# A change to a kernel

A Trainium2 kernel in Tile. Each change is traced through the code before it is run; then its result is given, and at the end why.

## The inputs

From the reference program:

~~~python
D_MODEL = 1024
BATCH = 1
SEQ = 256
DEPTH = 2
CTX_LEN = 256
GRID_W = 64
NORM_EPS = 1e-6
N_BRANCH = 3
N_MOD = 6
BRANCH_DIM = D_MODEL // 2
SGU_GROUP_DIM = 128
SGU_GROUPS = BRANCH_DIM // SGU_GROUP_DIM
SGU_DIM = SGU_GROUPS * SGU_GROUP_DIM
SGU_CHUNK = 128
NA_HEAD_DIM = 64
NA_HEADS = BRANCH_DIM // NA_HEAD_DIM
NA_DIM = NA_HEADS * NA_HEAD_DIM
NA_WIN_ROWS = 8
NA_WIN_COLS = 16
ROPE_THETA = 10000.0
NEG_INF = -1e30
HY_DIM = BRANCH_DIM
HY_ORDER = 2
HY_EMB = 33
HY_FILTER_HIDDEN = 64
HY_SHORT_CONV = 3
HY_FAST_DECAY_PCT = 0.3
HY_SLOW_DECAY_PCT = 1.5
HY_DECAY_TARGET = 1e-2
D_FF = 128 * ((8 * D_MODEL + 3 * 128 - 1) // (3 * 128))
FFN_CONV = 3
OFF_SGU = 0
OFF_QKV = OFF_SGU + 2 * SGU_DIM
OFF_HY = OFF_QKV + 3 * NA_DIM
OFF_GATE = OFF_HY + (HY_ORDER + 1) * HY_DIM
IN_COLS = OFF_GATE + N_BRANCH * D_MODEL
kernel_name = 'hybrid_diffusion_trunk'
_first_inputs = setup_inputs
_narrow_inputs = setup_inputs
~~~

The reference program's inputs, by name, type and shape:

~~~text
x: float32 [1, 256, 1024]
c: float32 [1, 1024]
ctx: float32 [1, 256, 1024]
c_ctx: float32 [1024]
ada_w: float32 [2, 1024, 6144]
ada_b: float32 [2, 6144]
norm1_g: float32 [2, 1024]
norm2_g: float32 [2, 1024]
w_in: float32 [2, 1024, 7168]
sgu_norm_g: float32 [2, 512]
sgu_w: float32 [2, 4, 128, 128]
sgu_b: float32 [2, 4, 128]
na_rpb: float32 [2, 8, 15, 31]
hy_conv_w: float32 [2, 3, 1536]
hy_conv_b: float32 [2, 1536]
hy_filt_w1: float32 [2, 33, 64]
hy_filt_b1: float32 [2, 64]
hy_filt_w2: float32 [2, 64, 64]
hy_filt_b2: float32 [2, 64]
hy_filt_w3: float32 [2, 64, 2048]
hy_sin_freq: float32 [2, 64]
hy_skip: float32 [2, 2, 512]
w_branch: float32 [2, 3, 512, 1024]
w_out: float32 [2, 1024, 1024]
ffn_w_up: float32 [2, 1024, 5632]
ffn_conv_w: float32 [2, 3, 2816]
ffn_conv_b: float32 [2, 2816]
ffn_w_down: float32 [2, 2816, 1024]
final_norm_g: float32 [1024]
~~~

## The kernel

This version passes the check below. Parts that the changes do not touch are left out, as marked.

~~~python
from collections import deque
from contextlib import ExitStack
import numpy as np
import concourse.bass as bass
import concourse.tile as tile
from concourse import mybir
from concourse.masks import make_identity
from concourse._compat import with_exitstack
F32 = mybir.dt.float32
F32R = mybir.dt.float32r
BF16 = mybir.dt.bfloat16
AF = mybir.ActivationFunctionType
ALU = mybir.AluOpType
AX = mybir.AxisListType
PSUM = bass.MemoryType.PSUM
D = 1024
KD = 8
L = 256
DEPTH = 2
IN_COLS = 7168
D_FF = 2816
KF = 22
HD = 64
NH = 8
EPS = 1e-6
NEG = -1e30
TWO_PI = 2.0 * np.pi
# ... lines 28 to 30 left out
MAGIC = 12582912.0
PI_IN = 3.1415925
P_CC = 0
P_AB = P_CC + 16
P_N1 = P_AB + 96
P_N2 = P_N1 + 16
P_NF = P_N2 + 16
P_HW = P_NF + 8
P_HB = P_HW + 72
P_FW = P_HB + 24
P_FB = P_FW + 132
P_F = P_FB + 44
P_W1 = P_F + 6
P_W2 = P_W1 + 128
P_END = P_W2 + 128
K_FWD = 0
K_INV = K_FWD + 512
K_COS = K_INV + 512
K_SIN = K_COS + 256
K_POS = K_SIN + 256
K_END = K_POS + 256
# ... lines 52 to 81 left out
def trunk_kernel(ctx: ExitStack, tc: tile.TileContext, A: dict, out: bass.AP):
    nc = tc.nc
    mm, act, vec, pool = nc.tensor.matmul, nc.scalar.activation, nc.vector, nc.gpsimd
    cst = ctx.enter_context(tc.tile_pool(name="cst", bufs=1))
    wraw = ctx.enter_context(tc.tile_pool(name="wraw", bufs=RAWB + 1))
    unit = ctx.enter_context(tc.tile_pool(name="unit", bufs=NU))
    small = ctx.enter_context(tc.tile_pool(name="small", bufs=4))
    psm = ctx.enter_context(tc.tile_pool(name="psm", bufs=4, space=PSUM))
    pss = ctx.enter_context(tc.tile_pool(name="pss", bufs=4, space=PSUM))
    ctx.enter_context(tc.manual_schedule())
    def U(name, dt=F32, n=512):
        return unit.tile([128, n], dt, tag="u", name=name)
    def fm(name, n, T, dt=F32):
        if T == 512:
            return [U(name, dt) for _ in range(n)]
        r = []
        for _ in range((n + 1) // 2):
            u = U(name, dt)
            r += [u[:, 0:256], u[:, 256:512]]
        return r[:n]
    def load_x():
        for k in range(KD):
            xT[k] = U("xT")
            nc.sync.dma_start(out=xT[k], in_=xsrc[k])
    def SP(name="sp"):
        return pss.tile([128, 512], F32, tag="s", name=name)
    xT = [None] * KD
    prm = cst.tile([128, P_END], F32, name="prm")
    kst = cst.tile([128, K_END], F32, name="kst")
    ident = cst.tile([128, 128], F32, name="ident")
    ones = cst.tile([128, 128], F32, name="ones")
    epsd = cst.tile([128, 1], F32, name="epsd")
    warm = cst.tile([128, 1], F32, name="warm")
    hs = cst.tile([128, 256], F32R, name="hs")
    scb = [cst.tile([128, D], F32, name=f"scb{m}") for m in range(2)]
    scc = cst.tile([128, KD, 32], F32, name="scc")
    mod = [cst.tile([128, 48, 2], F32, name=f"mod{l}") for l in range(DEPTH)]
    gs = [cst.tile([128, 2, KD, 2], F32, name=f"gs{l}") for l in range(DEPTH)]
# ... lines 120 to 124 left out
    vec.memset(epsd, EPS)
    vec.memset(scc, 0.0)
    side = deque()
    def pump(n=1):
        for _ in range(n):
            if not side:
                return
            try:
                next(side[0])
            except StopIteration:
                side.popleft()
    def drain(g):
        while g in side:
            try:
                next(g)
            except StopIteration:
                side.remove(g)
    def start(g):
        side.append(g)
        return g
    def split(src, hi, lo):
        nc.scalar.copy(hi, src)
        vec.tensor_tensor(out=lo, in0=src, in1=hi, op=ALU.subtract)
    stages = []
    def step(g):
        try:
            next(g)
            return True
        except StopIteration:
            return False
    def evacuate(g):
        if g is not None and step(g):
            stages.append(g)
    def advance():
        stages[:] = [g for g in stages if step(g)]
    def flush():
        while stages:
            advance()
    ctl = {}
    items = []
    def dense(src, kt, ncols, use, kind="m"):
        items.append((kind, src, kt, ncols, use))
    def cuts(kind, kt, ncols):
        if kind == "m":
            return [[(k, min(k + 4, kt), c, c + 128) for k in range(0, kt, 4)] for c in range(0, ncols, 128)]
        return [[(k, k + 2, 0, ncols) for k in range(0, kt, 2)]]
    def native(src, use):
        items.append(("n", src, 0, 0, use))
    def call(f, wait=True):
        items.append(("c", None, wait, 0, f))
    def run_items():
        loads = [i for i, it in enumerate(items) if it[0] not in "cn"]
        nats = [i for i, it in enumerate(items) if it[0] == "n"]
        raw, parts, spl, last = {}, [], {}, {}
        st = {"load": 0, "hi": 0, "lo": 0}
        for n, i in enumerate(loads):
            for j, ps in enumerate(cuts(*items[i][0:1], *items[i][2:4])):
                parts += [(n, i, q) for q in ps]
                last[i, j] = len(parts)
        def load_to(n):
            while st["load"] < min(n, len(loads)):
                i = loads[st["load"]]
                kind, src, kt, ncols, _ = items[i]
                t = wraw.tile([128, 2048], F32, tag="w", name="w")
                v = t[:, 0:kt * ncols].rearrange("p (k n) -> p k n", k=kt)
                nc.sync.dma_start(out=v, in_=src)
                raw[i] = v
                st["load"] += 1
        def part(n):
            ln, i, (k0, k1, c0, c1) = parts[n]
            return (U("wp", F32R)[:, 0:(k1 - k0) * (c1 - c0)].rearrange("p (k n) -> p k n", k=k1 - k0),
                    raw[i][:, k0:k1, c0:c1])
        def hi_to(n):
            while st["hi"] < min(n, len(parts)):
                load_to(parts[st["hi"]][0] + 1)
                h, src = part(st["hi"])
                nc.scalar.copy(h, src)
                spl[st["hi"]] = [h]
                st["hi"] += 1
        def lo_to(n):
            while st["lo"] < min(n, len(parts)):
                l_, src = part(st["lo"])
                vec.tensor_tensor(out=l_, in0=src, in1=spl[st["lo"]][0], op=ALU.subtract)
                spl[st["lo"]].append(l_)
                st["lo"] += 1
        def prime(n):
            hi_to(ctl["at"] + n)
            lo_to(ctl["at"] + n)
        def load_native():
            if nats:
                i = nats.pop(0)
                raw[i] = wraw.tile([128, 2048], F32, tag="w", name="wn")
                nc.sync.dma_start(out=raw[i], in_=items[i][1])
        ctl.update(due=0, at=0, ahead=AHEAD[0], load=load_to, prime=prime)
        pos = 0
        for i, it in enumerate(items):
            if it[0] == "c":
                if it[2]:
                    flush()
                it[4]()
                continue
            if it[0] == "n":
                if i not in raw:
                    load_native()
                it[4](raw.pop(i))
                load_native()
                continue
            load_to(pos + RAWB + (not nats))
            qs = cuts(it[0], it[2], it[3])
            def piece(j, more=True, i=i, qs=qs):
                n = last[i, j]
                ahead = ctl["ahead"] if more else 0
                hi_to(n + ahead + (2 if more else 0))
                advance()
                lo_to(n + ahead)
                ctl["at"] = n
                W = []
                for m, (k0, k1, c0, c1) in enumerate(qs[j]):
                    h, l_ = spl.pop(n - len(qs[j]) + m)
                    W += [(h[:, k], l_[:, k]) for k in range(k1 - k0)]
                return W
            it[4](piece)
            pos += 1
    def mm_k(outs, W, R, k, s0, s1, n):
        rh, rl = R[0][k][:, s0:s1], R[1][k][:, s0:s1]
        if len(outs) == 1:
            (o,), (wh, wl) = outs, W[0][k]
            mm(o, lhsT=wh, rhs=rl, start=(k == 0), stop=False)
            mm(o, lhsT=wh, rhs=rh, start=False, stop=False)
            mm(o, lhsT=wl, rhs=rh, start=False, stop=(k == n - 1))
            return
        for o, w in zip(outs, W):
            mm(o, lhsT=w[k][0], rhs=rh, start=(k == 0), stop=False)
            mm(o, lhsT=w[k][1], rhs=rh, start=False, stop=False)
        for o, w in zip(outs, W):
            mm(o, lhsT=w[k][0], rhs=rl, start=False, stop=(k == n - 1))
    def fm_run(tiles, R, s0, s1, mid=None):
        n = len(R[0])
        ps = [psm.tile([128, 512], F32, tag="m", name="mm") for _ in tiles]
        for k in range(n):
            mm_k([p[:, 0:s1 - s0] for p in ps], [W for W, _, _ in tiles], R, k, s0, s1, n)
        if mid:
            mid()
        for (_, evac, m), p in zip(tiles, ps):
            evacuate(evac(m, p, s0, s1))
            ctl["due"] += ctl["pace"][(s1 - s0) // 256 - 1 if n > 4 else 3]
            pump(int(ctl["due"]))
            ctl["due"] %= 1
    def fm_chunk(R, segs, evac, nm=2):
        def use(piece):
            for m in range(nm):
                W = piece(m)
                for (s0, s1) in segs:
                    fm_run([(W, evac, m)], R, s0, s1)
        return use
    def fm_edge(R, segs, evac, nm, st, total, hooks, pair=False):
        def use(piece):
            m = 0
            while m < nm:
                step_ = 2 if pair and not st else 1
                ts = [(piece(m + i, i == 0), evac, m + i) for i in range(step_)]
                m += step_
                st.extend(ts)
                fm_run(ts, R, *segs[0], hooks.get((len(st) - 1, "mid")))
                if hooks.get((0, len(st) - 1)):
                    hooks[0, len(st) - 1]()
            if len(st) < total:
                return
            if len(segs) == 2:
                for i in range(total):
                    advance()
                    fm_run([st[i]], R, *segs[1])
                    st[i] = None
                    if hooks.get((1, i)):
                        hooks[1, i]()
            st.clear()
        return use
    def silu_c():
        act(out=scc[:, :, 0:2], in_=prm[:, P_CC:P_CC + 16].rearrange("p (k m) -> p k m", m=2), func=AF.Silu)
    def ada(l, ch, k):
        src = A["ada_w"][l, k * 128:(k + 1) * 128, ch * 2048:(ch + 1) * 2048]
        def use(w):
            if k == 0:
                ada.ps = psm.tile([128, 512], F32, tag="m", name="ada")
            ps = ada.ps
            v = w.rearrange("p (t j i) -> p j t i", j=4, i=32)
            for j in range(4):
                mm(ps[32 * j:32 * j + 32, :], lhsT=scc[:, k, :], rhs=v[:, j], start=(k == 0), stop=(k == KD - 1),
                   tile_position=(0, 32 * j))
            if k == KD - 1:
                ada_evac(l, ch, ps)
            pump()
        native(src, use)
    def spread_c():
        for m in range(2):
            pool.dma_start(out=scb[m], in_=A["cc"][m:m + 1, :].to_broadcast([128, D]))
            act(out=scb[m], in_=scb[m], func=AF.Silu)
    def ada_f(l, ch, k, rows):
        def use(w):
            if ch == k == 0:
                spread_c()
            junk = U("junk", BF16, 1024)
            for t in range(2):
                for m in range(rows):
                    f = ch * 16 + 2 * k + t
                    vec.scalar_tensor_tensor(out=junk, in0=w[:, t * 1024:(t + 1) * 1024], scalar=1.0, in1=scb[m],
                                             op0=ALU.mult, op1=ALU.mult, accum_out=mod[l][:, f, m:m + 1])
            if k == KD - 1:
                t0 = ch * 16
                b = prm[:, P_AB + 48 * l + t0:P_AB + 48 * l + t0 + 16].unsqueeze(2).to_broadcast([128, 16, rows])
                o = mod[l][:, t0:t0 + 16, 0:rows]
                vec.tensor_tensor(out=o, in0=o, in1=b, op=ALU.add)
                gains(l, ch, rows)
        native(A["ada_t"][l - 1, ch * KD + k], use)
    def gains(l, ch, rows):
        if ch != 1:
            w_, g_ = (0, P_N1) if ch == 0 else (1, P_N2)
            sc = mod[l][:, 8 + 24 * w_:16 + 24 * w_, 0:rows]
            g = prm[:, g_ + 8 * l:g_ + 8 * l + 8].unsqueeze(2).to_broadcast([128, KD, rows])
            vec.scalar_tensor_tensor(out=gs[l][:, w_, :, 0:rows], in0=sc, scalar=1.0, in1=g, op0=ALU.add, op1=ALU.mult)
    def ada_evac(l, ch, ps):
        tr = U("adat")
        vec.transpose(out=tr, in_=ps)
        t0 = ch * 16
        b = prm[:, P_AB + 48 * l + t0:P_AB + 48 * l + t0 + 16].unsqueeze(2).to_broadcast([128, 16, 2])
        vec.tensor_tensor(out=mod[l][:, t0:t0 + 16, :], in0=tr.rearrange("p (t i) -> p t i", i=32)[:, :, 0:2], in1=b,
                          op=ALU.add)
        gains(l, ch, 2)
    sq_acc, diag, rbc = {}, {}, {}
    def sq_add(k, s):
        v = xT[k][:, s * 256:(s + 1) * 256]
        if k == KD - 1 and s == 0:
            act(out=warm, in_=epsd, func=AF.Sqrt)
        t = U("sqt")
        act(out=t[:, 0:256], in_=v, func=AF.Square)
        if k == 0:
            sq_acc[s] = [t]
        elif k < KD - 1:
            a = sq_acc[s][0]
            vec.tensor_tensor(out=a[:, 0:256], in0=a[:, 0:256], in1=t[:, 0:256], op=ALU.add)
        else:
            sq_acc[s].append(t)
    def rms_a(s):
        ps = SP("ssum")
        for i, a in enumerate(sq_acc.pop(s)):
            for t in range(2):
                mm(ps[:, 2 * t:2 * t + 2], lhsT=a[:, t * 128:(t + 1) * 128], rhs=ones[:, 0:2], start=(i == t == 0),
                   stop=(i == t == 1))
        r = small.tile([128, 4], F32, tag="r", name="r")
        act(out=r, in_=ps[:, 0:4], func=AF.Sqrt, scale=1.0 / D, bias=epsd)
        vec.reciprocal(out=r, in_=r)
        diag[s] = U("diag")
        for t in range(2):
            vec.tensor_scalar(out=diag[s][:, t * 128:(t + 1) * 128], in0=ident, scalar1=r[:, 2 * t:2 * t + 1],
                              scalar2=None, op0=ALU.mult)
    def rms_b(s):
        rbc[s] = SP("rb")
        mm(rbc[s][:, 0:256], lhsT=ones, rhs=diag.pop(s)[:, 0:256], start=True, stop=True)
    def norm_c(l, w, s, H):
        rb = rbc.pop(s)
        c = slice(s * 256, (s + 1) * 256)
        t = {}
        for k in range(KD + 1):
            if k < KD:
                t[k] = U("hn")
                vec.scalar_tensor_tensor(out=t[k][:, 0:256], in0=xT[k][:, c], scalar=gs[l][:, w, k, s:s + 1],
                                         in1=rb[:, 0:256], op0=ALU.mult, op1=ALU.mult)
                act(out=H[0][k][:, c], in_=t[k][:, 0:256], func=AF.Identity, bias=mod[l][:, 24 * w + k, s:s + 1])
            if k:
                vec.scalar_tensor_tensor(out=H[1][k - 1][:, c], in0=t.pop(k - 1)[:, 0:256],
                                         scalar=mod[l][:, 24 * w + k - 1, s:s + 1], in1=H[0][k - 1][:, c],
                                         op0=ALU.add, op1=ALU.subtract)
                yield
    spectra = {}
    def filt_sin(l):
        b1, b2, fr = (prm[0:64, P_F + 3 * l + i:P_F + 3 * l + i + 1] for i in range(3))
        w1 = prm[0:33, P_W1 + 64 * l:P_W1 + 64 * l + 64]
        w2 = prm[0:64, P_W2 + 64 * l:P_W2 + 64 * l + 64]
        h = U("fs")[0:64, 0:256]
        def layer(w, rhs, b, out_):
            ps = SP("fps")
            mm(ps[0:64, 0:256], lhsT=w, rhs=rhs, start=True, stop=True)
            a, n = U("fa"), U("fn")
            a, n = a[0:64, 0:256], n[0:64, 0:256]
            vec.tensor_scalar(out=a, in0=ps[0:64, 0:256], scalar1=b, scalar2=fr, op0=ALU.add, op1=ALU.mult)
            vec.tensor_scalar(out=n, in0=a, scalar1=float(1.0 / TWO_PI), scalar2=MAGIC, op0=ALU.mult, op1=ALU.add)
            vec.tensor_scalar(out=n, in0=n, scalar1=MAGIC, scalar2=None, op0=ALU.subtract)
            for cst_ in (C1, C2, C3):
                vec.scalar_tensor_tensor(out=a, in0=n, scalar=-cst_, in1=a, op0=ALU.mult, op1=ALU.add)
            vec.tensor_scalar(out=a, in0=a, scalar1=-PI_IN, scalar2=PI_IN, op0=ALU.max, op1=ALU.min)
            act(out=out_, in_=a, func=AF.Sin)
        layer(w1, kst[0:33, K_POS:K_POS + 256], b1, h)
        yield
        layer(w2, h, b2, h)
        yield
        split(h, hs[0:64, :], hs[64:128, :])
    def fwd(i):
        return kst[:, K_FWD + 128 * i:K_FWD + 128 * (i + 1)]
    def inv(i):
        return kst[:, K_INV + 128 * i:K_INV + 128 * (i + 1)]
    def filt_load(l, n, q, later=False):
        dec = [U("dec") for _ in range(2)]
        w3 = [U("w3") for _ in range(2)]
        skip = U("skip")
        for i in range(2):
            for r in range(2):
                q.dma_start(out=w3[i][64 * r:64 * r + 64, :],
                            in_=A["hy_filt_w3"][l, :, (2 * n + i) * 512:(2 * n + i + 1) * 512])
        for i in range(2):
            q.dma_start(out=dec[i], in_=A["dec"][:, i, :])
        def load_skip():
            q.dma_start(out=skip, in_=A["hy_skip"][l, n:n + 1, :].to_broadcast([128, 512]))
        if not later:
            load_skip()
        return dec, w3, skip, load_skip
    def filt(l, n, loaded, first=False):
        K = spectra.setdefault(l, [])
        dec, w3, skip, _ = loaded
        hd, w3s = {}, []
        for d in range(2):
            w3s.append((U("w3h", F32R), U("w3l", F32R)))
            split(w3[d], *w3s[d])
        for d, (wh, wl) in enumerate(w3s):
            yield
            for e in range(2):
                ps = SP("fh")
                mm(ps, lhsT=hs[:, e * 128:(e + 1) * 128], rhs=wh, start=True, stop=False)
                mm(ps, lhsT=hs[:, e * 128:(e + 1) * 128], rhs=wl, start=False, stop=True)
                hd[d, e] = U("hd")
                vec.tensor_tensor(out=hd[d, e], in0=ps, in1=dec[e], op=ALU.mult)
        pool.memset(hd[1, 0][0:1, :], 0.0)
        if first:
            yield
        tot = U("tot")
        act(out=tot, in_=hd[0, 0], func=AF.Abs)
        for de in ((0, 1), (1, 0), (1, 1)):
            t = U("abs")
            act(out=t, in_=hd[de], func=AF.Abs)
            (vec if first else pool).tensor_tensor(out=tot, in0=tot, in1=t, op=ALU.add)
        if first:
            yield
        sd = {}
        for e in range(2):
            sd[0, e], sd[1, e] = U("fe"), U("fo")
            vec.tensor_tensor(out=sd[0, e], in0=hd[0, e], in1=hd[1, e], op=ALU.add)
            vec.tensor_tensor(out=sd[1, e], in0=hd[0, e], in1=hd[1, e], op=ALU.subtract)
        del hd
        yield
        yield
        ps = SP("nsum")
        for c in range(4):
            mm(ps[:, 2 * c:2 * c + 2], lhsT=tot[:, c * 128:(c + 1) * 128], rhs=ones[:, 0:2], start=True, stop=True)
        r = small.tile([128, 8], F32, tag="rn", name="rn")
        vec.tensor_scalar(out=r, in0=ps[:, 0:8], scalar1=float(L), scalar2=None, op0=ALU.mult)
        vec.reciprocal(out=r, in_=r)
        for c in range(4):
            vec.tensor_scalar(out=tot[:, c * 128:(c + 1) * 128], in0=ident, scalar1=r[:, 2 * c:2 * c + 1],
                              scalar2=None, op0=ALU.mult)
        pool.tensor_scalar(out=skip, in0=skip, scalar1=1.0 / L, scalar2=None, op0=ALU.mult)
        yield
        nrm = SP("nrm")
        mm(nrm, lhsT=ones, rhs=tot, start=True, stop=True)
        for c in range(2):
            pe, po = SP("Fe"), SP("Fo")
            mm(pe, lhsT=fwd(2 * c), rhs=sd[c, 0], start=True, stop=True)
            mm(po, lhsT=fwd(2 * c + 1), rhs=sd[c, 1], start=True, stop=True)
            te = U("te")
            nc.scalar.copy(te, pe)
            for sgn in range(2):
                r = U("K")
                if c == 0:
                    vec.tensor_tensor(out=r, in0=te, in1=po, op=ALU.subtract if sgn else ALU.add)
                elif sgn == 0:
                    vec.tensor_tensor(out=r, in0=te, in1=po, op=ALU.add)
                else:
                    vec.tensor_tensor(out=r, in0=po, in1=te, op=ALU.subtract)
                vec.tensor_tensor(out=r, in0=r, in1=nrm, op=ALU.mult)
                if c == 0:
                    pool.tensor_tensor(out=r, in0=r, in1=skip, op=ALU.add)
                K.append(r)
            yield
    def filters(gens, todo):
        loaded = None
        for g in gens + todo:
            nxt = filt_load(*todo.pop(0), pool) if todo else None
            yield from filt(*g, loaded) if isinstance(g, tuple) else g
            loaded = nxt
    def hyena(l, nseg, part):
        K = spectra[l]
        tm = {}
        for s in range(nseg):
# ... lines 516 to 525 left out
        for s in range(nseg):
            z = [tm[s, 0, 0], tm[s, 0, 1]]
            for n in range(2):
# ... lines 529 to 542 left out
                Y = []
                for (p_, t_, a_, b_) in ((P, T, Aa, Ba), (Pp, Tp, Ab, Bb)):
                    yr, yi, m1, m2 = U("yr"), U("yi"), U("m1"), U("m2")
                    pool.tensor_tensor(out=m1, in0=t_, in1=b_, op=ALU.mult)
                    vec.tensor_tensor(out=yr, in0=p_, in1=a_, op=ALU.mult)
                    vec.tensor_tensor(out=yi, in0=p_, in1=b_, op=ALU.mult)
# ... lines 549 to 554 left out
                G, H = [P, Pp], [T, Tp]
# ... lines 556 to 586 left out
    def sgu(l, nseg, u, v):
# ... lines 588 to 590 left out
        wsT = U("wsT")
        pool.dma_start(out=wsT, in_=A["sgu_w"][l])
        pool.dma_start(out=gB, in_=A["sgu_norm_g"][l:l + 1, :].to_broadcast([128, 512]))
        pool.dma_start(out=bB, in_=A["sgu_b"][l:l + 1, :].to_broadcast([128, 512]))
        ss = small.tile([128, 4], F32, tag="ss", name="ss")
        for t in range(nt):
# ... lines 597 to 606 left out
        for g in range(4):
# ... lines 608 to 611 left out
            m = U("mixs")
            b = bB[:, g * 128:(g + 1) * 128].unsqueeze(1).to_broadcast([128, nt, 128])
            vec.tensor_tensor(out=m[:, 0:nt * 128].rearrange("p (t q) -> p t q", q=128),
                              in0=ps[:, 0:nt * 128].rearrange("p (t q) -> p t q", q=128), in1=b, op=ALU.add)
            vec.tensor_tensor(out=u[g], in0=m[:, 0:nt * 128], in1=u[g], op=ALU.mult)
            yield
    def attention(l, qk, v, o, nseg):
        cos, sin = (kst[:, c:c + 256].unsqueeze(1).to_broadcast([128, 2, 256]) for c in (K_COS, K_SIN))
        swapped, Q, K, bias = {}, {}, {}, {}
        def swap(pr):
            if pr < 4:
                swapped[pr] = U("rt")
                for i in range(4):
                    nc.scalar.dma_start(out=swapped[pr][32 * i:32 * i + 32, :],
                                        in_=qk[0, pr][32 * (i ^ 1):32 * (i ^ 1) + 32, :])
        def rope(pr):
            if pr < 4:
                x, t = qk[0, pr].rearrange("p (j n) -> p j n", j=2), swapped.pop(pr)
                y = t.rearrange("p (j n) -> p j n", j=2)
                pool.tensor_tensor(out=y, in0=y, in1=sin, op=ALU.mult)
                vec.tensor_tensor(out=x, in0=x, in1=cos, op=ALU.mult)
                vec.tensor_tensor(out=qk[0, pr], in0=qk[0, pr], in1=t, op=ALU.add)
# ... lines 634 to 650 left out
        def load_bias(pr):
            if pr < 4:
                for e in range(2):
                    bias[pr, e] = U("bias")
                    pool.dma_start(out=bias[pr, e].rearrange("p (t n) -> p t n", t=2), in_=A["rpb"][l, pr * 2 + e])
        def scores(group):
            r = []
            for s, pr, qt, e in group:
# ... lines 659 to 666 left out
                mx = small.tile([128, 1], F32, tag="mx", name="mx")
                sm = small.tile([128, 1], F32, tag="sm", name="sm")
                vec.tensor_reduce(out=mx, in_=ps[:, 0:nk], axis=AX.X, op=ALU.max, negate=True)
                P = U("P_")
# ... lines 671 to 676 left out
        def trans(s, P):
            nk = 4 if s == 0 else 2
            r = []
            for j0 in range(0, nk, 2):
                ps = SP("PT")
                for j in range(2):
                    for qt in range(2):
                        nc.tensor.transpose(ps[:, (2 * j + qt) * 128:(2 * j + qt + 1) * 128],
                                            P[qt][:, (j0 + j) * 128:(j0 + j + 1) * 128], ident)
                r.append(U("PTs"))
                nc.scalar.copy(r[-1], ps)
            return r
        def values(s, pr, PT):
            nk = 4 if s == 0 else 2
            v0 = 0 if s == 0 else 2
            ps = SP("pv")
            for j in range(nk):
                for e in range(2):
                    h = 2 * pr + e
                    mm(ps[64 * e:64 * e + 64, 0:256], lhsT=v[v0 + j][:, h * 64:(h + 1) * 64],
                       rhs=PT[e][j // 2][:, (j % 2) * 256:(j % 2) * 256 + 256], start=(j == 0), stop=(j == nk - 1),
                       tile_position=(0, 64 * e))
            nc.scalar.copy(o[pr][:, s * 256:(s + 1) * 256], ps[:, 0:256])
        def prepare():
            swap(0)
            load_bias(0)
            yield
            rope(0)
            swap(1)
            yield
            stack(0, 0)
            yield
            stack(0, 1)
# ... lines 710 to 714 left out
        def turn(i):
            _, (s, pr, qt, e), P = scored.popleft()
            both = probs.setdefault((s, pr, e), [])
            both.append(P)
            if len(both) == 2:
                ready[s, pr] = i
                turned.setdefault((s, pr), []).append(trans(s, probs.pop((s, pr, e))))
# ... lines 722 to 743 left out
    def layer(l):
        nseg = 2 if l < DEPTH - 1 else 1
        T = 256 * nseg
        full = [(0, T)]
        S = {}
        w_in = A["w_in"][l].rearrange("(k p) n -> p k n", p=128)
        def col(c0, n=256):
            return w_in[:, :, c0:c0 + n]
        def norm_hooks(l, w, H, nx, first, nseg):
            g = {}
            def apply(s, n=KD):
                if s not in g:
                    rms_b(s)
                    g[s] = norm_c(l, w, s, H())
                for _ in range(n):
                    next(g[s], None)
# ... lines 760 to 771 left out
        def begin():
            ctl["ahead"] = AHEAD[l]
            ctl["pace"] = PACE[l]
            S["H"] = NH1[0]
            S["u"] = fm("u", 4, T)
            S["v"] = [U("v") for _ in range(2 * nseg)]
        call(begin)
        def late(f):
            def use(piece):
                f()(piece)
            return use
        def u_evac(c):
            def ev(m, ps, s0, s1):
                act(out=S["u"][c * 2 + m][:, s0:s1], in_=ps[:, 0:s1 - s0], func=AF.Gelu)
            return ev
# ... lines 787 to 793 left out
        def tm_use(c, ntt, dst, func):
            def use(piece):
                W = piece(0)
                rh, rl = S["H"]
                for t in range(ntt):
                    ps = psm.tile([128, 512], F32, tag="m", name="mt")
                    o = ps[:, 0:256]
                    for k in range(KD):
                        wh, wl = W[k]
                        x, y = rh[k][:, t * 128:(t + 1) * 128], rl[k][:, t * 128:(t + 1) * 128]
                        mm(o, lhsT=x, rhs=wl, start=(k == 0), stop=False)
                        mm(o, lhsT=x, rhs=wh, start=False, stop=False)
                        mm(o, lhsT=y, rhs=wh, start=False, stop=(k == KD - 1))
                    act(out=S[dst][t][:, c * 256:(c + 1) * 256], in_=o, func=func)
                    if t % ctl["pace"][2] == ctl["pace"][2] - 1:
                        pump()
# ... lines 810 to 812 left out
        def go_sgu():
            S["sgu"] = start(sgu(l, nseg, S["u"], S["v"]))
            if l == 0:
                start(filters([spectra.pop("rest")], [(0, 1)]))
            S["part"] = []
        call(go_sgu)
        def hy_evac(c):
            def ev(m, ps, s0, s1):
                t = c * 2 + m
                w = prm[:, P_HW + 36 * l + 3 * t:P_HW + 36 * l + 3 * t + 3]
                b = prm[:, P_HB + 12 * l + t:P_HB + 12 * l + t + 1]
                if nseg == 1 and t % 2 == 1:
                    y = S["hyu"][:, 256:512]
                else:
                    S["hyu"] = U("pc")
                    y = S["hyu"][:, 0:T]
                act(out=y, in_=ps[:, 0:T], func=AF.Identity, scale=w[:, 1:2], bias=b)
                conv_sides(y, ps, w)
                S["part"].append(y)
            return ev
        def conv_sides(y, ps, w):
            yv = y.rearrange("p (s n) -> p s n", n=256)
            pv = ps[:, 0:y.shape[1]].rearrange("p (s n) -> p s n", n=256)
            vec.scalar_tensor_tensor(out=yv[:, :, 1:256], in0=pv[:, :, 0:255], scalar=w[:, 0:1], in1=yv[:, :, 1:256],
                                     op0=ALU.mult, op1=ALU.add)
            vec.scalar_tensor_tensor(out=yv[:, :, 0:255], in0=pv[:, :, 1:256], scalar=w[:, 2:3], in1=yv[:, :, 0:255],
                                     op0=ALU.mult, op1=ALU.add)
        ada_todo = [(l, ch, k) for ch in (1, 2) for k in range(KD)] if l == 0 else []
        def hy_chunks():
            for c in range(6):
                dense(col(2560 + c * 256), KD, 256, late(lambda c=c: fm_chunk(S["H"], full, hy_evac(c))))
                if ada_todo:
                    ada(*ada_todo.pop(0))
            def go():
                S["hy"] = start(hyena(l, nseg, S["part"]))
            call(go)
        def qk_evac(i, c):
            def ev(m, ps, s0, s1):
                for s in range(s1 // 256):
                    act(out=S["qk"][s, c * 2 + m][:, i * 256:(i + 1) * 256], in_=ps[:, s * 256:(s + 1) * 256], func=AF.Copy,
                        scale=1.0 if i else HD ** -0.5)
            return ev
        def qkv_chunks():
            def alloc():
                S["qk"] = {(s, m): U("qk") for s in range(2) for m in range(4)}
                S["va"] = [U("va") for _ in range(4)]
# ... lines 859 to 865 left out
            def go():
                S["o"] = fm("o", 4, T)
                S["at"] = start(attention(l, S["qk"], S["va"], S["o"], nseg))
                next(S["at"])
# ... lines 870 to 877 left out
            def f():
                drain(S[("sgu", "at", "hy")[b]])
                src = S["u"] if b == 0 else S["o"] if b == 1 else S["part"][8:12]
                S["B"] = [fm("bh", 4, T, F32R), fm("bl", 4, T, F32R)]
                for i in range(4):
                    split(src[i], S["B"][0][i], S["B"][1][i])
                if b == ORDER[-1] and l == 0:
                    load_x()
                if b == 0:
                    S["m"] = fm("m", KD, T)
                    S.pop("u"), S.pop("v")
            return f
        def gate_evac(b, j):
            def ev(m, ps, s0, s1):
                if m == 0:
                    S["g", b, j] = fm("gt", 2, T)
                act(out=S["g", b, j][m], in_=ps[:, 0:T], func=AF.Tanh, scale=0.5)
            return ev
# ... lines 896 to 911 left out
        ORDER = (0, 2, 1)
# ... lines 913 to 924 left out
                def before(b=b, j=j):
                    if b == ORDER[-1]:
                        if j == 0:
                            S["M"] = [[], []]
                        for i in range(2):
                            S["M"][i] += fm("Mh" if i == 0 else "Ml", 2, T, F32R)
                call(before, False)
                dense(wb[:, :, j * 256:(j + 1) * 256], 4, 256, late(lambda b=b, j=j: fm_chunk(S["B"], full, br_evac(b, j))))
        def m_done():
            for n in ("part", "qk", "va", "o", "B", "m", "H"):
                S.pop(n)
        call(m_done)
        def res_evac(gate_t, j, nm, last):
            def ev(m, ps, s0, s1):
                t = j * nm + m
                for s in range(s0 // 256, s1 // 256):
                    xs = xT[t][:, s * 256:(s + 1) * 256]
                    vec.scalar_tensor_tensor(out=xs, in0=ps[:, s * 256 - s0:(s + 1) * 256 - s0],
                                             scalar=mod[l][:, gate_t + t, s:s + 1], in1=xs, op0=ALU.mult, op1=ALU.add)
                    if last:
                        sq_add(t, s)
            return ev
        w_out = A["w_out"][l].rearrange("(k p) n -> p k n", p=128)
        after = {2: {(0, i): n for i, n in enumerate(EUS, 1)}, 1: {}}[nseg]
        before2, after2 = norm_hooks(l, 1, lambda: S["H"], 4, after, nseg)
        st2, st3 = [], []
        def alloc_h2():
            S["H"] = [fm("hh", KD, T, F32R), fm("hl", KD, T, F32R)]
        for j in range(4):
            if j == 3:
                call(alloc_h2, False)
            ev = res_evac(16, j, 2, True)
            dense(w_out[:, :, j * 256:(j + 1) * 256], KD, 256,
                  late(lambda ev=ev, j=j: fm_edge(S["M"], full, ev, 2, st2, 2, {}, pair=True) if j == 0 and nseg == 1 else
                       fm_chunk(S["M"], full, ev) if j < 2 else
                       fm_edge(S["M"], halves, ev, 2, st2, 4, before2)))
        def begin2():
            S["mid"] = [[], []]
        call(begin2)
        def a_evac(j):
            def ev(m, ps, s0, s1):
                t = j * 2 + m
                w = prm[:, P_FW + 66 * l + 3 * t:P_FW + 66 * l + 3 * t + 3]
                b = prm[:, P_FB + 22 * l + t:P_FB + 22 * l + t + 1]
                y = S["a", j][m][:, s0:s1]
                act(out=y, in_=ps[:, 0:s1 - s0], func=AF.Identity, scale=w[:, 1:2], bias=b)
                conv_sides(y, ps, w)
                yield
                act(out=y, in_=y, func=AF.Gelu)
            return ev
        def b_evac(j):
            def ev(m, ps, s0, s1):
                y, hi, lo = (S[n, j][m][:, s0:s1] for n in ("a", "mh", "ml"))
                vec.tensor_tensor(out=y, in0=ps[:, 0:s1 - s0], in1=y, op=ALU.mult)
                yield
                nc.scalar.copy(hi, y)
                yield
                vec.tensor_tensor(out=lo, in0=y, in1=hi, op=ALU.subtract)
            return ev
        up = A["ffn_w_up"][l].rearrange("(k p) n -> p k n", p=128)
        down = A["ffn_w_down"][l].rearrange("(k p) n -> p k n", p=128)
        nxt_ada = [(l + 1, ch, k) for ch in range(3) for k in range(KD)] if l + 1 < DEPTH else []
        def next_ada(n=1):
            for _ in range(n):
                if nxt_ada:
                    l_, ch, k = nxt_ada.pop(0)
                    ada_f(l_, ch, k, 2 if ch == 0 else 1)
        def up_pair(j):
            def pre():
                S["a", j] = fm("a", 2, T)
                S["mh", j], S["ml", j] = fm("mh", 2, T, F32R), fm("ml", 2, T, F32R)
                S["mid"][0] += S["mh", j]
                S["mid"][1] += S["ml", j]
            call(pre, False)
            aw, bw = up[:, :, j * 256:(j + 1) * 256], up[:, :, D_FF + j * 256:D_FF + (j + 1) * 256]
            total = EU if nseg == 2 else 4
            use = lambda ev, at: (fm_edge(S["H"], halves, ev(j), 2, st3, total, after2, pair=at == 0 and nseg == 1)
                                  if at < total else fm_chunk(S["H"], full, ev(j)))
            dense(aw, KD, 256, late(lambda: use(a_evac, 4 * j)))
            if j:
                next_ada()
            dense(bw, KD, 256, late(lambda: use(b_evac, 4 * j + 2)))
        if l + 1 < DEPTH:
            before3, after3 = norm_hooks(l + 1, 0, lambda: NH1[0], 4, {(0, 1): 2, (0, 2): 3, (0, 3): 4}, 2)
            NH1[1] = after3
        else:
            before3 = {(0, 3): lambda: (rms_a(0), rms_b(0))}
        def alloc_h1():
            if l + 1 < DEPTH:
                NH1[0] = [fm("hh", KD, 512, F32R), fm("hl", KD, 512, F32R)]
        def down_half(k0, k1, last):
            def pre():
                S["R"] = [S["mid"][0][k0:k1], S["mid"][1][k0:k1]]
            call(pre)
            st4 = []
            for m in range(KD):
                if last and m == 7:
                    call(alloc_h1, False)
                ev = res_evac(40, m, 1, last)
                dense(down[:, k0:k1, m * 128:(m + 1) * 128], k1 - k0, 128,
                      late(lambda m=m, ev=ev: fm_edge(S["R"], halves, ev, 1, st4, 4, before3) if last and m >= 4 else
                           fm_chunk(S["R"], full, ev, 1)))
                next_ada()
            def post():
                for i in range(k0, k1):
                    S["mid"][0][i] = S["mid"][1][i] = None
                S.pop("R")
            call(post)
        for j in range(11):
            up_pair(j)
            if j >= AJ:
                next_ada()
            if j == FJ and l + 1 < DEPTH:
                call(lambda: start(filters([filt_sin(l + 1)], [(l + 1, 0), (l + 1, 1)])), False)
            if j == 6:
                down_half(0, 12, False)
        down_half(12, 22, True)
    NH1 = [None, {}]
    def first():
        load_x()
        f0 = filt_load(0, 0, nc.sync, True)
        nc.sync.dma_start(out=kst[:, 0:K_INV], in_=A["kst"][:, 0:K_INV])
        aw = {}
        for c in range(4):
            for k in range(KD):
                aw[k, c] = U("aw")
                src = A["ada_w"][0, k * 128:(k + 1) * 128, 0:2048].rearrange("p (h c) -> p h c", h=2)
                nc.sync.dma_start(out=aw[k, c].rearrange("p (h c) -> p h c", h=2), in_=src[:, :, c * 256:(c + 1) * 256])
            if LOADAT[c]:
                ctl["load"](LOADAT[c])
        f0[3]()
        ctl["load"](RAWB)
        silu_c()
        g, f = filt_sin(0), filt(0, 0, f0, True)
        sq = [U("sqt") for _ in range(KD)]
        def square(k0, k1):
            for k in range(k0, k1):
                act(out=sq[k], in_=xT[k], func=AF.Square)
        def add(eng, a, b):
            eng.tensor_tensor(out=sq[a], in0=sq[a], in1=sq[b], op=ALU.add)
        square(0, 4)
        step(g)
        square(4, KD)
        for k in range(1, 5):
            add(pool, 0, k)
        step(g)
        add(vec, 5, 6)
        add(vec, 5, 7)
        add(vec, 0, 5)
        ps = SP("ssum")
        for i in range(4):
            mm(ps[:, 2 * i:2 * i + 2], lhsT=sq[0][:, i * 128:(i + 1) * 128], rhs=ones[:, 0:2], start=True, stop=True)
        step(f)
        step(g)
        r = small.tile([128, 8], F32, tag="rn", name="r")
        act(out=r, in_=ps[:, 0:8], func=AF.Sqrt, scale=1.0 / D, bias=epsd)
        vec.reciprocal(out=r, in_=r)
        dg, rb = U("diag"), SP("rb")
        for i in range(4):
            vec.tensor_scalar(out=dg[:, i * 128:(i + 1) * 128], in0=ident, scalar1=r[:, 2 * i:2 * i + 1],
                              scalar2=None, op0=ALU.mult)
        step(f)
        mm(rb, lhsT=ones, rhs=dg, start=True, stop=True)
        def gemv(c):
            ps = SP("ada")
            for k in range(KD):
                v = aw[k, c].rearrange("p (t j i) -> p j t i", j=4, i=32)
                for j in range(4):
                    mm(ps[32 * j:32 * j + 32, 0:128], lhsT=scc[:, k, :], rhs=v[:, j],
                       start=(k == 0), stop=(k == KD - 1), tile_position=(0, 32 * j))
            tr = U("adat")
            vec.transpose(out=tr[:, 0:128], in_=ps[:, 0:128])
            two = lambda v: v.rearrange("p (h t) m -> p h t m", h=2)
            o = two(mod[0][:, 0:16])[:, :, 2 * c:2 * c + 2]
            bb = prm[:, P_AB:P_AB + 16].rearrange("p (h t) -> p h t", h=2)[:, :, 2 * c:2 * c + 2]
            vec.tensor_tensor(out=o, in0=two(tr[:, 0:128].rearrange("p (t i) -> p t i", i=32))[:, :, :, 0:2],
                              in1=bb.unsqueeze(3).to_broadcast([128, 2, 2, 2]), op=ALU.add)
            gg = prm[:, P_N1 + 2 * c:P_N1 + 2 * c + 2].unsqueeze(2).to_broadcast([128, 2, 2])
            vec.scalar_tensor_tensor(out=gs[0][:, 0, 2 * c:2 * c + 2], in0=o[:, 1], scalar=1.0, in1=gg, op0=ALU.add,
                                     op1=ALU.mult)
        def norm(k):
            H, t = NH1[0], U("hn")
            for s in range(2):
                c = slice(s * 256, (s + 1) * 256)
                vec.scalar_tensor_tensor(out=t[:, c], in0=xT[k][:, c], scalar=gs[0][:, 0, k, s:s + 1], in1=rb[:, c],
                                         op0=ALU.mult, op1=ALU.mult)
                act(out=H[0][k][:, c], in_=t[:, c], func=AF.Identity, bias=mod[0][:, k, s:s + 1])
            for s in range(2):
                c = slice(s * 256, (s + 1) * 256)
                vec.scalar_tensor_tensor(out=H[1][k][:, c], in0=t[:, c], scalar=mod[0][:, k, s:s + 1],
                                         in1=H[0][k][:, c], op0=ALU.add, op1=ALU.subtract)
        NH1[0] = [fm("hh", KD, 512, F32R), fm("hl", KD, 512, F32R)]
        gemv(0)
        norm(0)
        ctl["prime"](1)
        norm(1)
        step(f)
        ctl["prime"](2)
        spectra["rest"] = f
        nc.sync.dma_start(out=kst[:, K_INV:K_POS], in_=A["kst"][:, K_INV:K_POS])
        tiles = []
        def run(W, t0, t1, k0, k1):
            for k in range(k0, k1):
                cut = [{k: [w[:, (t % 2) * 128:(t % 2) * 128 + 128] for w in W[t // 2][k]]} for t in range(t0, t1)]
                mm_k(tiles[t0:t1], cut, NH1[0], k, 0, 512, KD)
        def use_a(piece, evac):
            use_a.piece = piece
        def use_b(piece, evac):
            tiles.extend(psm.tile([128, 512], F32, tag="m", name="mm") for _ in range(4))
            W = [use_a.piece(0, False)]
            run(W, 0, 2, 0, 2)
            ctl["prime"](1)
            step(f)
            gemv(1)
            norm(2)
            W.append(piece(0, False))
            run(W, 2, 4, 0, 2)
            norm(3)
            run(W, 0, 4, 2, 3)
            gemv(2)
            norm(4)
            run(W, 0, 4, 3, 4)
            norm(5)
            step(f)
            run(W, 0, 4, 4, 5)
            gemv(3)
            norm(6)
            step(f)
            run(W, 0, 4, 5, 6)
            norm(7)
            run(W, 0, 4, 6, 7)
            step(f)
            ctl["prime"](4)
            for t in range(4):
                run(W, t, t + 1, 7, 8)
                evacuate(evac(t // 2)(t % 2, tiles[t], 0, 512))
        first.use = [use_a, use_b]
    call(first)
    for l in range(DEPTH):
        layer(l)
    def finish():
        rb = rbc.pop(0)
        for k in range(KD):
            o = U("fin")
            vec.scalar_tensor_tensor(out=o[:, 0:256], in0=xT[k][:, 0:256], scalar=prm[:, P_NF + k:P_NF + k + 1],
                                     in1=rb[:, 0:256], op0=ALU.mult, op1=ALU.mult)
            (nc.scalar if k % 2 else nc.sync).dma_start(out=out[k * 128:(k + 1) * 128, :], in_=o[:, 0:256])
    call(finish)
    run_items()
NU = 76
RAWB = 3
AHEAD = (4, 6)
PACE = ((1, 1, 2, 1), (1, 2, 1, 0.34))
LEAD = 2
EU, EUS = 6, (3, 3, 2, 1)
AJ, FJ = 5, 6
LAGS, LAGV = (1, 2), (1, 2)
HYY = (1, 1)
LOADAT = (1, 2, 0, 0)
_NAMES = ["xT", "prm", "kst", "dec", "ada_w", "ada_t", "cc", "w_in", "sgu_w", "sgu_norm_g", "sgu_b", "rpb", "hy_filt_w3", "hy_skip",
          "w_branch", "w_out", "ffn_w_up", "ffn_w_down"]
def layout(i):
    i = {n: np.asarray(a) for n, a in i.items()}
    f32 = np.float32
    r = {}
    r["xT"] = np.concatenate([i["x"][0].T, i["ctx"][0].T], axis=1)
    p = np.zeros((128, P_END), f32)
    def cols(v):
        v = v.reshape(v.shape[:-1] + (-1, 128))
        return np.moveaxis(v, -1, 0)
    p[:, P_CC:P_CC + 16] = np.moveaxis(cols(np.stack([i["c"][0], i["c_ctx"]])), 1, 2).reshape(128, -1)
    p[:, P_AB:P_AB + 96] = cols(i["ada_b"]).reshape(128, -1)
    p[:, P_N1:P_N1 + 16] = cols(i["norm1_g"]).reshape(128, -1)
    p[:, P_N2:P_N2 + 16] = cols(i["norm2_g"]).reshape(128, -1)
    p[:, P_NF:P_NF + 8] = cols(i["final_norm_g"]).reshape(128, -1)
    p[:, P_HW:P_HW + 72] = np.moveaxis(cols(i["hy_conv_w"]), 2, 3).reshape(128, -1)
    p[:, P_HB:P_HB + 24] = cols(i["hy_conv_b"]).reshape(128, -1)
    p[:, P_FW:P_FW + 132] = np.moveaxis(cols(i["ffn_conv_w"]), 2, 3).reshape(128, -1)
    p[:, P_FB:P_FB + 44] = cols(i["ffn_conv_b"]).reshape(128, -1)
    for l in range(DEPTH):
        for j, n in enumerate(("hy_filt_b1", "hy_filt_b2", "hy_sin_freq")):
            p[:64, P_F + 3 * l + j] = i[n][l]
        p[:33, P_W1 + 64 * l:P_W1 + 64 * l + 64] = i["hy_filt_w1"][l]
        p[:64, P_W2 + 64 * l:P_W2 + 64 * l + 64] = i["hy_filt_w2"][l]
    r["prm"] = p
    r["kst"], r["dec"] = constants()
    r["ada_w"] = i["ada_w"][0:1]
    r["ada_t"] = i["ada_w"][1:].transpose(0, 2, 1).reshape(DEPTH - 1, 24, 2, 128, D).transpose(0, 1, 3, 2, 4).reshape(
        DEPTH - 1, 24, 128, 2 * D)
    r["cc"] = np.stack([i["c"][0], i["c_ctx"]])
    idx = np.arange(IN_COLS)
    qk = idx[1024:2048].reshape(2 * NH, 2, 2, 16).transpose(0, 2, 1, 3).reshape(-1)
    idx[1024:2048] = qk
    r["w_in"] = i["w_in"][:, :, idx]
    r["sgu_w"] = i["sgu_w"].transpose(0, 3, 1, 2).reshape(DEPTH, 128, 512)
    r["sgu_norm_g"] = i["sgu_norm_g"]
    r["sgu_b"] = i["sgu_b"].reshape(DEPTH, 512)
    col = np.arange(64)
    start = np.clip(col - 8, 0, 48)
    mask = (col[None, :] >= start[:, None]) & (col[None, :] < start[:, None] + 16)
    dc = np.clip(col[None, :] - col[:, None] + 15, 0, 30)
    row = np.arange(4)
    dr = row[None, :] - row[:, None] + 7
    b = i["na_rpb"][:, :, dr][..., dc]
    b = np.where(mask, b, f32(NEG)).astype(f32)
    b = b.transpose(0, 1, 2, 4, 3, 5).reshape(DEPTH, NH, 2, 128, 256)
    r["rpb"] = b.transpose(0, 1, 3, 2, 4)
    for n in ("hy_filt_w3", "hy_skip", "w_branch", "w_out", "ffn_w_up", "ffn_w_down"):
        r[n] = i[n]
    return {n: np.ascontiguousarray(r[n], dtype=f32) for n in _NAMES}
def kernel(**inputs):
    import concourse.bacc as _bacc
    from concourse.bass_utils import run_bass_kernel_spmd as _run
    arrays = layout(inputs)
    nc = _bacc.Bacc("TRN2", target_bir_lowering=False, num_devices=1)
    args = {n: nc.dram_tensor(n, a.shape, F32, kind="ExternalInput").ap() for n, a in arrays.items()}
    o = nc.dram_tensor("outT", (D, L), F32, kind="ExternalOutput").ap()
    with tile.TileContext(nc) as tc:
        trunk_kernel(tc, args, o)
    r = _run(nc, [arrays], core_ids=[0])
    return np.ascontiguousarray(r.results[0]["outT"].T)[None]
~~~

## The check

Each version is built for the chip and then run in the instruction-level simulator with its race detector on. The run must end, and the outputs must be finite and agree with the reference within bounds. A version can fail by a data race, a semaphore race, a deadlock, NaN or inf, wrong values, a read of memory that it has not written, or a refusal by the build. The simulator fills memory that was never written with NaN and refuses most reads of bytes that still belong to an earlier tile. Tile gives a tile its slot at its first write; tiles of one tag take their slots in the order in which the code first writes them, while other ready work may be reordered; a deadlock over slots is found when the kernel is built. The race detector takes semaphore waits and drains, with what follows from them, as order. Queue order serves between TensorE's matmuls and transposes, except in the row-tile case below; on another engine it does not order a compute instruction's write after an earlier compute instruction's read, whatever the distance. It also counts as data races, when nothing orders them, two engines on one PSUM bank and 32-partition quadrant, reads included; two matmuls from different row tiles of one tiling mode into one bank and quadrant; and two Pool instructions in which different Q7 cores both read or both write the same 16 partitions, the cores being counted from each operand's start partition. A wait on an engine's compute instruction covers its earlier compute instructions. Most reads of SBUF or PSUM bytes last written under another tensor's name are refused, padding included.

## Change 1, to the kernel above

~~~diff
--- before.py
+++ after.py
@@ -317,7 +317,6 @@
         native(src, use)
     def spread_c():
         for m in range(2):
-            pool.dma_start(out=scb[m], in_=A["cc"][m:m + 1, :].to_broadcast([128, D]))
             act(out=scb[m], in_=scb[m], func=AF.Silu)
     def ada_f(l, ch, k, rows):
         def use(w):
~~~

### Trace

1. The diff has one hunk, in `spread_c`. It removes `pool.dma_start(out=scb[m], in_=A["cc"][m:m + 1, :].to_broadcast([128, D]))`. The line after it stays: `act(out=scb[m], in_=scb[m], func=AF.Silu)`. Buffers touched: `scb[0]` and `scb[1]`, each [128, 1024] F32, 4096 bytes per partition, in pool `cst` with bufs=1. The DRAM tensor `cc` loses its reader. No PSUM bank, shape or index changes.

2. Waits that leave with the removed line: the ScalarE Silu waited for the completion of the GpSimd-queue DMA, because it reads the bytes that DMA wrote. Tile generates semaphores from recorded accesses, so no hand-written increment is left without its partner. Question: can some wait now never be met? The wait and its increment disappear together, and the remaining edges are Silu write to VectorE read of `scb[m]`. No deadlock follows from this hunk.

3. Who writes `scb[m]` before the Silu? All printed mentions are:
   - the allocation `scb = [cst.tile([128, D], F32, name=f"scb{m}") for m in range(2)]`;
   - the Silu in `spread_c`, as both input and output;
   - the operand `in1=scb[m]` in `ada_f`.

   The printed setup writes are `vec.memset(epsd, EPS)` and `vec.memset(scc, 0.0)`, neither of which touches `scb`. `scc` is a different tile, filled from `prm` by `silu_c`. Lines 120 to 124 are left out and are not guessed at. No printed line writes `scb` apart from the in-place Silu.

4. Is `spread_c` reached? In layer 0, DEPTH is 2, so `nxt_ada = [(l + 1, ch, k) for ch in range(3) for k in range(KD)]` holds 24 entries. `up_pair(1)` is the first call with `if j: next_ada()`. It pops (1, 0, 0) and calls `ada_f(1, 0, 0, 2)`. When that item runs, `if ch == k == 0` holds and `spread_c()` is traced. Middle trip (1, 1, 3) and last trip (1, 2, 7) skip `spread_c` and only read `scb`. The call is therefore made exactly once, on every build.

5. Slot question: does the in-place Silu have an address for its input? Tile gives the slot at the first write, and the Silu's output is that first write. The same instruction then reads all 128 x 1024 elements of the tile before anything has been stored there. An own write in the same instruction does not provide the input, since ACTIVATE computes func(scale * in + bias) from the elements it reads.

6. Could those bytes have held something valid? `cst` is a one-buffer pool entered at the start and held for the whole kernel, and each constant tile has its own name. Its slots are not recycled from `unit` or `wraw`. The bytes behind `scb0` are thus memory that nothing has written, which the simulator holds as NaN. If they had belonged to another tile, the read would be refused for that reason. Both cases are a read of unwritten or foreign data.

7. Follow the value. Silu of NaN gives NaN in `scb[0]` and `scb[1]`. Each `scalar_tensor_tensor` in `ada_f` multiplies the weights by `scb[m]` and sums into `accum_out=mod[l][:, f, m:m + 1]`, so `mod[1]` becomes NaN for every f, m used. `gains(1, 0, 2)` carries it into `gs[1]`, and `norm_c` for layer 1 into H. The stream `xT`, the final norm and `out` would all be NaN. Finite wrong values are excluded: no printed path gives `scb` finite contents.

8. Race question: two engines on `scb`? ScalarE writes and VectorE reads through `in1=scb[m]`; this read-after-write is recorded by Tile and waited on. The in-place read and write belong to one instruction with identical patterns. No new unordered pair appears. `junk` and the native weight tile are unchanged.

9. Legality question: ScalarE with SBUF input and SBUF output, F32, 1024 free elements, is the same operand form as in the kernel above. An unused input `cc` in DRAM breaks no rule stated in the Trainium skill. Space is unchanged.

10. Weighing: one fault is found, certain on every schedule. The first instruction to meet it is the Silu of `scb[0]`, whose source has never been written. NaN in `mod[1]` and the output is only its consequence, so the never-written read is expected to be named first, with a NaN report as the nearest alternative. The expectation is a failure by a read of memory that was never written.

Verdict before the run: it reads memory that it has not written, or goes out of bounds (chance of passing: 2 in 100).

### Result

The version read memory that it had not written, or went out of bounds.

~~~text
RuntimeError: Attempt to read data for sbuf tensor scb0_82 (id: 13) accessed memory that's uninitialized
~~~

## Why change 1 failed

Another version passed the same check. Against the failing version:

~~~diff
--- before.py
+++ after.py
@@ -1121,6 +1121,8 @@
         ctl["prime"](2)
         spectra["rest"] = f
         nc.sync.dma_start(out=kst[:, K_INV:K_POS], in_=A["kst"][:, K_INV:K_POS])
+        for m in range(2):
+            pool.dma_start(out=scb[m], in_=A["cc"][m:m + 1, :].to_broadcast([128, D]))
         tiles = []
         def run(W, t0, t1, k0, k1):
             for k in range(k0, k1):
~~~

The removed `pool.dma_start(out=scb[m], in_=A["cc"][m:m + 1, :].to_broadcast([128, D]))` was the only line shown that put data into `scb`. What remains in `spread_c` is `act(out=scb[m], in_=scb[m], func=AF.Silu)`, which reads the tile it is the first to write. `up_pair(1)` queues `ada_f(1, 0, 0, 2)`, whose `if ch == k == 0` calls `spread_c`; with m = 0 the Silu reads `scb[0]`, and the message names `scb0_82` as uninitialized. The deciding rule, that a read of unwritten memory by an instruction like this Silu is refused, comes from the check and the message. `scb[1]` would likely fail the same way; not run.

In the passing kernel the DMA stood directly before each Silu, with Tile's wait between them. The repair issues both DMAs in `first`, long before `spread_c`; `cst` has bufs=1 and each `scb` tile its own name, so the data stays. It is a cure: the vectors from `cc` are loaded again.

A chip would be harmed too: by the code, layer 1's `mod[1]` would be built from leftover SBUF bytes in place of the conditioning vectors (not run on a chip).

The trace in hindsight. Step 3 decided it, by listing each printed use of `scb` and finding no writer before the Silu; step 5 added that an instruction's own output cannot supply its input. 

Recounted: 2 tiles of 1024 F32, 4096 bytes per partition; 24 entries in `nxt_ada`; `up_pair(1)` is the first to call `next_ada()`. Step 3 left lines 120 to 124 open; the message settles that they do not write `scb0`. The NaN path of step 7 was not reached, since the run stopped at the read. The single fault named is absent from the passing version.

To carry over. When a change removes or moves a load whose tile is next used by an in-place instruction, list every writer of that tile and confirm that one still comes before the in-place read; the instruction's own write does not count.
